# A change to a kernel

A Trainium2 kernel in Tile. Each change is traced through the code before it is run; then its result is given, and at the end why.

## The inputs

From the reference program:

~~~python
D_MODEL = 2048
BATCH = 1
SEQ = 256
DEPTH = 1
D_MIX = D_MODEL
ATTN_WIDTH = D_MIX // 2
HGRN_WIDTH = D_MIX - ATTN_WIDTH
ATTN_HEAD_DIM = 128
N_ATTN_HEADS = ATTN_WIDTH // ATTN_HEAD_DIM
HGRN_HEAD_DIM = 128
N_HGRN_HEADS = HGRN_WIDTH // HGRN_HEAD_DIM
IN_COLS = 3 * ATTN_WIDTH + 4 * HGRN_WIDTH
MOBA_BLOCK = 256
MOBA_TOPK = 3
MOBA_Q_BLOCK = 64
HGRN_CHUNK = 64
N_GROUPS = 4
EXPERTS_PER_GROUP = 4
N_EXPERTS = N_GROUPS * EXPERTS_PER_GROUP
TOPK_IN_GROUP = 2
D_EXPERT = D_MODEL // 2
RMS_EPS = 1e-6
kernel_name = "hymba_moba_hgrn2_hmoe_block"
_drawn_inputs = setup_inputs
def setup_inputs(seed: int = 0) -> dict:
    key = jax.random.key(seed)
    ks = jax.random.split(key, 16)
    f32 = jnp.float32
    def nrm(k, shape, scale):
        return jax.random.normal(k, shape, f32) * scale
    return {
        "x": nrm(ks[0], (BATCH, SEQ, D_MODEL), 1.0),
        "norm_mix_g": 1.0 + nrm(ks[1], (DEPTH, D_MODEL), 0.02),
        "w_in": nrm(ks[2], (DEPTH, D_MODEL, IN_COLS), D_MODEL ** -0.5),
        "hgrn_lb_logits": nrm(ks[3], (DEPTH + 1, HGRN_WIDTH), 0.5),
        "hgrn_out_norm_g": 1.0 + nrm(ks[4], (DEPTH, HGRN_HEAD_DIM), 0.02),
        "w_out": nrm(ks[5], (DEPTH, D_MIX, D_MODEL), D_MIX ** -0.5),
        "norm_ffn_g": 1.0 + nrm(ks[6], (DEPTH, D_MODEL), 0.02),
        "w_group_router": nrm(ks[7], (DEPTH, D_MODEL, N_GROUPS), D_MODEL ** -0.5),
        "b_group_router": nrm(ks[8], (DEPTH, N_GROUPS), 0.01),
        "w_expert_router": nrm(ks[9], (DEPTH, N_GROUPS, D_MODEL, EXPERTS_PER_GROUP), D_MODEL ** -0.5),
        "b_expert_router": nrm(ks[10], (DEPTH, N_GROUPS, EXPERTS_PER_GROUP), 0.01),
        "w_gate": nrm(ks[11], (DEPTH, N_EXPERTS, D_MODEL, D_EXPERT), D_MODEL ** -0.5),
        "w_up": nrm(ks[12], (DEPTH, N_EXPERTS, D_MODEL, D_EXPERT), D_MODEL ** -0.5),
        "w_down": nrm(ks[13], (DEPTH, N_EXPERTS, D_EXPERT, D_MODEL), D_EXPERT ** -0.5),
        "final_norm_g": 1.0 + nrm(ks[14], (D_MODEL,), 0.02),
    }
def setup_inputs(seed=0):
    import zlib
    import numpy as np
    out = dict(_drawn_inputs(seed))
    spreads = {}
    factors = {'hgrn_out_norm_g': 3.393,
     'b_group_router': 6.41,
     'b_expert_router': 21.365,
     'final_norm_g': 7.759,
     'norm_ffn_g': 4.038}
    for name, (base, spread) in spreads.items():
        noise = np.random.default_rng([zlib.crc32(name.encode()), seed]).standard_normal(out[name].shape)
        drawn = base * np.exp(spread * noise) if base else spread * noise
        out[name] = __import__('jax').numpy.asarray(drawn.astype(out[name].dtype))
    for name, factor in factors.items():
        out[name] = (out[name] * factor).astype(out[name].dtype)
    return out
~~~

## The kernel

This version passes the check below.

~~~python
from collections import deque
from contextlib import ExitStack
import concourse.bass as bass
import concourse.tile as tile
from concourse import mybir
from concourse.bass import ds
from concourse._compat import with_exitstack
F32 = mybir.dt.float32
F32R = mybir.dt.float32r
BF16 = mybir.dt.bfloat16
I32 = mybir.dt.int32
U8 = mybir.dt.uint8
AF = mybir.ActivationFunctionType
ALU = mybir.AluOpType
AX = mybir.AxisListType
PSUM = bass.MemoryType.PSUM
P = 128
T = 256
NT = 2
D = 2048
NC = D // P
H = 8
DH = 128
NG = 4
NE = 16
DE = 1024
CAP = 64
EPS = 1e-6
SCALE = DH ** -0.5
FAR = 1000.0
LEVELS = (1, 2, 4, 8, 16, 32, 64)
@with_exitstack
def hybrid_block_kernel(
    ctx: ExitStack,
    tc: tile.TileContext,
    x, norm_mix_g, w_in, hgrn_lb_logits, hgrn_out_norm_g, w_out, norm_ffn_g,
    w_group_router, b_group_router, w_expert_router, b_expert_router,
    w_gate, w_up, w_down, final_norm_g,
    out,
):
    nc = tc.nc
    mm = nc.tensor.matmul
    V = nc.vector
    S = nc.scalar
    cst = ctx.enter_context(tc.tile_pool(name="cst", bufs=1, side="left"))
    xpool = ctx.enter_context(tc.tile_pool(name="xpool", bufs=1, side="left"))
    cm = tc.alloc_tile_pool(name="cm", bufs=1, side="right")
    arena = ctx.enter_context(tc.tile_pool(name="arena", bufs=1, side="left"))
    pm = tc.alloc_tile_pool(name="pm", bufs=1, space=PSUM)
    def area(s, shape, dtype=F32, name="ar"):
        return arena.tile(shape, dtype, name=name, tag=f"a{s}")
    def pair(s, name):
        t = area(s, [P, 2, 1024], name=name)
        return t[:, 0], t[:, 1]
    def pbig():
        return pm.tile([P, 1024], F32, name="pp", tag="pp", bufs=2)
    def psmall():
        return pm.tile([P, 512], F32, name="pw", tag="pw", bufs=3)
    w_in_v = w_in[0].rearrange("(c p) f -> p c f", p=P)
    w_out_v = w_out[0].rearrange("(c p) f -> p c f", p=P)
    in_cols = []
    for g in range(2):
        in_cols += [1024 + 512 * g, 512 * g, 2048 + 512 * g]
    for g in range(2):
        in_cols += [4096 + 512 * g, 3072 + 512 * g, 5120 + 512 * g, 6144 + 512 * g]
    wseq = [(w_in_v, c, 4, col) for col in in_cols for c in range(0, NC, 4)]
    half0 = [(512 * b, 512) for b in range(4)]
    half1 = half0[:3] + [(1536, 256), (1792, 256)]
    for c0, blocks in ((0, half0), (8, half1)):
        wseq += [(w_out_v, c0 + c, 2048 // w, col) for col, w in blocks
                 for c in range(0, 8, 2048 // w)]
    raws = {}
    lastraw = None
    def issue_raw(i):
        nonlocal lastraw
        if i < len(wseq):
            src, c, k, col = wseq[i]
            w = 2048 // k
            raw = area(17 + i % 2, [P, k, w], name="raw")
            for h in ((0, k // 2), (k // 2, k)) if i == 0 else ((0, k),):
                lastraw = nc.sync.dma_start(
                    out=raw[:, h[0]:h[1]], in_=src[:, c + h[0]:c + h[1], col:col + w]).ins
            raws[i] = raw
    X = xpool.tile([P, NT, D], F32, name="X")
    xv = x[0].rearrange("(n p) d -> p n d", p=P)
    grow = cm.tile([16, P], F32, name="grow")
    S.dma_start(out=grow, in_=norm_mix_g.rearrange("o (c p) -> (o c) p", p=P))
    rows = cm.tile([32, P], F32, name="rows")
    frow = cst.tile([16, P], F32, name="frow")
    def load_x(q):
        nc.sync.dma_start(out=X[:, :, q * 512:(q + 1) * 512], in_=xv[:, :, q * 512:(q + 1) * 512])
    load_x(0)
    issue_raw(0)
    load_x(1)
    issue_raw(1)
    load_x(2)
    load_x(3)
    S.dma_start(out=rows[0:16], in_=norm_ffn_g.rearrange("o (c p) -> (o c) p", p=P))
    S.dma_start(out=rows[16:32], in_=hgrn_lb_logits.rearrange("a (h p) -> (a h) p", p=P))
    S.dma_start(out=frow, in_=final_norm_g.rearrange("(c p) -> c p", p=P))
    ident = cst.tile([P, P], F32, name="ident")
    nc.gpsimd.memset(ident, 1.0)
    nc.gpsimd.affine_select(out=ident, in_=ident, compare_op=ALU.is_equal, fill=0.0,
                            base=0, pattern=[[-1, P]], channel_multiplier=1)
    ones_f = cm.tile([P, 1], F32, name="ones_f")
    nc.gpsimd.memset(ones_f, 1.0)
    masks = {}
    for m in LEVELS[:5]:
        nb = 64 // m
        mf = cm.tile([P, nb, m], F32, name="mf", tag="mf", bufs=2)
        nc.gpsimd.memset(mf, 1.0)
        nc.gpsimd.affine_select(out=mf, in_=mf, compare_op=ALU.is_ge, fill=0.0, base=0,
                                pattern=[[-2 * m, nb], [0, m]], channel_multiplier=1)
        nc.gpsimd.affine_select(out=mf, in_=mf, compare_op=ALU.is_ge, fill=0.0, base=m - 1,
                                pattern=[[2 * m, nb], [0, m]], channel_multiplier=-1)
        mk = cm.tile([P, nb, m], U8, name=f"mask{m}")
        nc.gpsimd.tensor_copy(mk, mf)
        masks[m] = mk
    dist0 = cm.tile([P, P], F32, name="dist0")
    dist1 = cm.tile([P, T], F32, name="dist1")
    for dt_, n in ((dist0, 0), (dist1, 1)):
        w = P * (n + 1)
        nc.gpsimd.iota(dt_, pattern=[[1, w]], base=-P * n, channel_multiplier=-1,
                       allow_small_or_imprecise_dtypes=True)
        nc.gpsimd.affine_select(out=dt_, in_=dt_, compare_op=ALU.is_ge, fill=-1e37,
                                base=P * n, pattern=[[-1, w]], channel_multiplier=1)
    slot = cst.tile([P, P], F32, name="slot")
    nc.gpsimd.iota(slot.rearrange("p (a s) -> p a s", a=2), pattern=[[0, 2], [1, CAP]],
                   base=-int(FAR), channel_multiplier=0, allow_small_or_imprecise_dtypes=True)
    before = cst.tile([P, P], BF16, name="before")
    nc.gpsimd.memset(before, 1.0)
    nc.gpsimd.affine_select(out=before, in_=before, compare_op=ALU.is_ge, fill=0.0,
                            base=-1, pattern=[[1, P]], channel_multiplier=-1)
    ones = cst.tile([P, P], BF16, name="ones")
    nc.gpsimd.memset(ones, 1.0)
    fold = cst.tile([P, 20], F32, name="fold")
    nc.gpsimd.memset(fold, 0.0)
    for j in range(4):
        nc.gpsimd.affine_select(out=fold, in_=fold, compare_op=ALU.not_equal, fill=1.0,
                                base=-32 * j, pattern=[[-1, 20]], channel_multiplier=1)
    rev = cst.tile([P, 4], F32, name="rev")
    nc.gpsimd.iota(rev, pattern=[[-1, 4]], base=4, channel_multiplier=0,
                   allow_small_or_imprecise_dtypes=True)
    ssq = cst.tile([P, NT, 5], F32, name="ssq")
    rf = cst.tile([P, NT], F32, name="rf")
    nc.gpsimd.memset(rf, 1.0)
    rin = cm.tile([P, NT], F32, name="rin")
    def rstd(dst, src, width):
        V.tensor_scalar(dst, src, 1.0 / width, EPS, ALU.mult, ALU.add)
        V.reciprocal(dst, dst)
        S.activation(dst, dst, AF.Sqrt)
    hTh = [area(0 + i, [P, 8, T], F32R, name="hTh") for i in range(2)]
    hTl = [area(2 + i, [P, 8, T], F32R, name="hTl") for i in range(2)]
    oTh = [area(4 + i, [P, 8, T], F32R, name="oTh") for i in range(2)]
    oTl = [area(6 + i, [P, 8, T], F32R, name="oTl") for i in range(2)]
    cols = cst.tile([P, 48], F32, name="cols")
    gmix = cols[:, 0:16]
    gffn = cols[:, 16:32]
    def columns(dst, src, k):
        pc = psmall()
        nc.tensor.transpose(pc[:, :k], src, ident[:k, :k])
        V.tensor_copy(dst, pc[:, :k])
    columns(gmix, grow, 16)
    bgq = deque()
    def step(k=1):
        while k and bgq:
            try:
                next(bgq[0])
                k -= 1
            except StopIteration:
                bgq.popleft()
    def drain():
        while bgq:
            step()
    pieces = [(e, kind, i) for e in range(NE) for kind in range(3) for i in range(8)]
    first = [15, 16, 10, 11, 0, 1, 2, 3, 12, 13, 9, 14, 8, 4, 6, 17, 18, 5, 7, 19, 20, 21]
    NSLOT = len(first)
    alias = first[13:16]
    cycle = [s for s in first if s not in alias]
    loaded = {}
    nxt = 0
    def slot_of(idx):
        return first[idx] if idx < NSLOT else cycle[(idx - NSLOT) % len(cycle)]
    def load():
        nonlocal nxt
        e, kind, i = pieces[nxt]
        wt = area(slot_of(nxt), [P, 2048], name="wt")
        if kind < 2:
            src = (w_gate, w_up)[kind][0, e].rearrange("(c p) f -> p c f", p=P)
            nc.sync.dma_start(out=wt.rearrange("p (a b) -> p a b", a=2),
                              in_=src[:, 2 * i:2 * i + 2, :])
        elif e < NE - 1:
            nc.sync.dma_start(out=wt, in_=w_down[0, e, i * P:(i + 1) * P, :])
        else:
            b, hf = i // 2, i % 2
            k = 4 if b < 3 else 2
            for a in range(0, 4, k):
                r0 = (hf * 4 + a) * P
                nc.sync.dma_start(
                    out=wt.rearrange("p (a b) -> p a b", a=4)[:, a:a + k],
                    in_=w_down[0, e, r0:r0 + k * P, b * 512:(b + 1) * 512].rearrange(
                        "(c p) f -> p c f", p=P))
        loaded[nxt] = wt
        nxt += 1
    unit = 0
    ahead = {12, 20, 100, 104}
    ahead |= {112 + u for u in (1, 3, 6, 8, 11, 13, 16, 18, 21, 23, 26, 30)}
    def units():
        nonlocal unit
        i = unit // 2
        raw = raws.pop(i)
        k = raw.shape[1] // 2
        for hf in range(2):
            t = area(19 + unit % 3, [P, 2, k, 1024 // k], F32R, name="whl")
            S.activation(t[:, 0], raw[:, k * hf:k * hf + k], AF.Copy)
            V.tensor_tensor(t[:, 1], raw[:, k * hf:k * hf + k], t[:, 0].bitcast(F32),
                            ALU.subtract)
            if hf == 1:
                issue_raw(i + 2)
            if unit in ahead:
                with tc.issue_after(lastraw):
                    load()
            unit += 1
            yield t[:, 0], t[:, 1]
    def proj_t(hook=None):
        pp = pbig()
        for c4 in range(0, NC, 4):
            for c2, (hi, lo) in enumerate(units()):
                c = c4 + 2 * c2
                if hook:
                    hook(c)
                for k in range(2):
                    ah, al = hTh[c // 8][:, c % 8 + k], hTl[c // 8][:, c % 8 + k]
                    for j in range(4):
                        cs = slice(j * P, (j + 1) * P)
                        o = pp[:, j * T:(j + 1) * T]
                        st = c == 0 and k == 0
                        sp = c == NC - 2 and k == 1
                        mm(o, hi[:, k, cs], ah, start=st and j % 2 == 0, stop=False,
                           skip_group_check=True)
                        mm(o, hi[:, k, cs], al, start=False, stop=False, skip_group_check=True)
                        mm(o, lo[:, k, cs], ah, start=False, stop=sp, skip_group_check=True)
                step()
        return pp.rearrange("p (h t) -> p h t", h=4)
    def proj_n(aTh, aTl, c0=0, c1=NC, w=512):
        pp = pbig().rearrange("p (n f) -> p n f", n=2)[:, :, 0:w]
        c = c0
        while c < c1:
            for hi, lo in units():
                for k in range(1024 // w):
                    for n in range(NT):
                        ts = slice(n * P, (n + 1) * P)
                        ah, al = aTh[c // 8][:, c % 8, ts], aTl[c // 8][:, c % 8, ts]
                        mm(pp[:, n], ah, hi[:, k], start=c == c0, stop=False)
                        mm(pp[:, n], ah, lo[:, k], start=False, stop=False)
                        mm(pp[:, n], al, hi[:, k], start=False, stop=c == c1 - 1)
                    c += 1
                step()
        return pp
    h_last = [None]
    def h_chunks(c):
        pt = psmall().rearrange("p (k t) -> p k t", k=2)
        for k in range(2):
            for n in range(NT):
                nc.tensor.transpose(pt[:, k, n * P:(n + 1) * P],
                                    X[:, n, (c + k) * P:(c + k + 1) * P], ident)
        for k in range(2):
            dh, dl = hTh[c // 8][:, c % 8 + k], hTl[c // 8][:, c % 8 + k]
            h_last[0] = S.activation(dh, pt[:, k], AF.Copy, scale=gmix[:, c + k:c + k + 1]).ins
            V.scalar_tensor_tensor(dl, pt[:, k], gmix[:, c + k:c + k + 1], dh.bitcast(F32),
                                   ALU.mult, ALU.subtract)
    rB = cm.tile([P, T], F32, name="rB")
    dg = cm.tile([P, NT, P], F32, name="dg")
    lb = cm.tile([P, H], F32, name="lb")
    lbc = cm.tile([P, H], F32, name="lbc")
    gno = cm.tile([P, DH], F32, name="gno")
    bias = cst.tile([P, 20], F32, name="bias")
    wr = cm.tile([P, NC, 32], F32, name="wr")
    nc.gpsimd.memset(wr, 0.0)
    gfr = cm.tile([P, NC], F32, name="gfr")
    def early():
        for i in range(4):
            for n in range(NT):
                with tc.issue_after(h_last[0]):
                    jk = cst.tile([P, 512], BF16, name="jk", tag="jk", bufs=1)
                    S.activation(jk, X[:, n, i * 512:(i + 1) * 512], AF.Square,
                                 accum_out=ssq[:, n, i:i + 1])
        V.tensor_reduce(rin, ssq[:, :, 0:4], AX.X, ALU.add)
        rstd(rin, rin, D)
        yield
        for n in range(NT):
            V.tensor_scalar(dg[:, n], ident, rin[:, n:n + 1], None, ALU.mult)
        pr_ = psmall()
        mm(pr_[:, :T], ones_f.to_broadcast([P, P]), dg.rearrange("p n t -> p (n t)"), start=True, stop=True)
        V.tensor_copy(rB, pr_[:, :T])
        yield
        columns(cols[:, 16:48], rows, 32)
        lbm = cm.tile([P, H], F32, name="lbm")
        lbe = cm.tile([P, 2, H], F32, name="lbe")
        V.tensor_tensor(lbm, cols[:, 32:40], cols[:, 40:48], ALU.max)
        for a in range(2):
            V.tensor_tensor(lbe[:, a], cols[:, 32 + 8 * a:40 + 8 * a], lbm, ALU.subtract)
        S.activation(lbe, lbe, AF.Exp)
        V.tensor_tensor(lbm, lbe[:, 0], lbe[:, 1], ALU.add)
        V.reciprocal(lbm, lbm)
        V.tensor_tensor(lb, lbe[:, 0], lbm, ALU.mult)
        V.tensor_scalar(lbc, lb, -1.0, 1.0, ALU.mult, ALU.add)
        yield
        with tc.issue_after(lastraw):
            nc.sync.dma_start(out=gno, in_=hgrn_out_norm_g[0:1, :].to_broadcast([P, DH]))
            nc.sync.dma_start(out=bias[:, :NE], in_=b_expert_router.rearrange(
                "o g e -> o (g e)").to_broadcast([P, NE]))
            nc.sync.dma_start(out=bias[:, NE:],
                              in_=b_group_router[0:1, :].to_broadcast([P, NG]))
        yield
        for col, w in half1:
            j, c = w // P, col // P
            with tc.issue_after(lastraw):
                nc.sync.dma_start(out=gfr[:, c:c + j], in_=norm_ffn_g[0, col:col + w].rearrange(
                    "(p j) -> p j", j=j))
                nc.sync.dma_start(out=wr[:, c:c + j, NE:NE + NG],
                                  in_=w_group_router[0, col:col + w, :].rearrange(
                                      "(p j) g -> p j g", j=j))
                for g in range(NG):
                    nc.sync.dma_start(
                        out=wr[:, c:c + j, 4 * g:4 * g + 4],
                        in_=w_expert_router[0, g, col:col + w, :].rearrange(
                            "(p j) e -> p j e", j=j))
            yield
        V.tensor_tensor(wr, wr, gfr.unsqueeze(2).to_broadcast([P, NC, 32]), ALU.mult)
        yield
    rBh = rB.unsqueeze(1).to_broadcast([P, 4, T])
    def hgrn(f, k, q, AT, sc, later):
        for h2 in range(2):
            pa = psmall().rearrange("p (a t) -> p a t", a=4)
            for a in range(4):
                h, n = 2 * h2 + a // 2, a % 2
                ts = slice(n * P, (n + 1) * P)
                mm(pa[:, a], k[:, h, ts], q[:, h, ts], start=True, stop=True)
            V.tensor_tensor(AT[:, 2 * h2:2 * h2 + 2].rearrange("p h n t -> p (h n) t"), pa,
                            ident.unsqueeze(1).to_broadcast([P, 4, P]), ALU.mult)
        V.tensor_tensor(q, q, f, ALU.mult)
        yield
        G = f
        go = 0
        for m in LEVELS:
            pa = psmall().rearrange("p (a j) -> p a j", a=8)
            for h in range(4):
                for n in range(NT):
                    ts = slice(n * P, (n + 1) * P)
                    if m < 32:
                        mm(pa[:, 2 * h + n], k[:, h, ts],
                           q[:, h, ts].rearrange("p (b z m) -> p b z m", z=2, m=m)[:, :, 1],
                           start=True, stop=True)
                    else:
                        for s in range(0, P, 2 * m):
                            c = n * P + s
                            mm(pa[s:s + m, 2 * h + n, 0:m], k[:, h, c:c + m],
                               q[:, h, c + m:c + 2 * m], start=True, stop=True)
            nbt = T // (2 * m)
            Gp = G.rearrange("p h (b z) -> p (h b) z", z=2)
            kk = k.rearrange("p h (b z m) -> p (h b) z m", z=2, m=m)
            qq = q.rearrange("p h (b z m) -> p (h b) z m", z=2, m=m)
            V.tensor_tensor(qq[:, :, 1], qq[:, :, 1],
                            Gp[:, :, 0:1].to_broadcast([P, 4 * nbt, m]), ALU.mult)
            V.tensor_tensor(kk[:, :, 0], kk[:, :, 0],
                            Gp[:, :, 1:2].to_broadcast([P, 4 * nbt, m]), ALU.mult)
            if m < 64:
                G2 = sc[:, go:go + 4 * nbt].rearrange("p (h b) -> p h b", h=4)
                go += 4 * nbt
                V.tensor_tensor(G2.rearrange("p h b -> p (h b)"), Gp[:, :, 0], Gp[:, :, 1],
                                ALU.mult)
                G = G2
            if m < 32:
                V.copy_predicated(
                    AT.rearrange("p h n (b z m) -> p (h n) b z m", z=2, m=m)[:, :, :, 1],
                    masks[m].unsqueeze(1).to_broadcast([P, 8, 64 // m, m]),
                    pa.rearrange("p a (b m) -> p a b m", m=m))
            else:
                for s in range(0, P, 2 * m):
                    V.tensor_copy(AT.rearrange("p h n t -> p (h n) t")[s:s + m, :, s + m:s + 2 * m],
                                  pa[s:s + m, :, 0:m])
            yield
        off = sc[:, 1024:1536].rearrange("p (h t) -> p h t", h=4)
        pa = psmall().rearrange("p (h t) -> p h t", h=4)
        for h in range(4):
            mm(pa[:, h], k[:, h, 0:P], q[:, h, P:T], start=True, stop=True)
        S.activation(off, pa, AF.Copy)
        yield
        while "vv" not in later:
            yield
        vv = later["vv"]
        o = later["o_"]
        os_ = cm.tile([P, NT, 4], F32, name="os", tag="os", bufs=2)
        for n in range(NT):
            po = psmall().rearrange("p (h e) -> p h e", h=4)
            for h in range(4):
                hs = slice(h * DH, (h + 1) * DH)
                mm(po[:, h], AT[:, h, n], vv[:, n, hs], start=True, stop=n == 0)
                if n == 1:
                    mm(po[:, h], off[:, h], vv[:, 0, hs], start=False, stop=True)
            S.activation(o[:, n], po, AF.Copy)
            for h in range(4):
                jk = cm.tile([P, DH], BF16, name="jko", tag="jko", bufs=2)
                S.activation(jk, po[:, h], AF.Square, accum_out=os_[:, n, h:h + 1])
            yield
        rstd(os_, os_, DH)
        for n in range(NT):
            for h in range(4):
                V.scalar_tensor_tensor(o[:, n, h], o[:, n, h], os_[:, n, h:h + 1], gno,
                                       ALU.mult, ALU.mult)
        later["o"] = o
        yield
    def gate_out(g, sg, later):
        og = later["o"]
        V.tensor_tensor(og, og, sg.rearrange("p n (h e) -> p n h e", h=4), ALU.mult)
        yield
        for h2 in range(2):
            pt = psmall().rearrange("p (h t) -> p h t", h=2)
            for k in range(2):
                for n in range(NT):
                    nc.tensor.transpose(pt[:, k, n * P:(n + 1) * P], og[:, n, 2 * h2 + k], ident)
            cs = slice(4 * g + 2 * h2, 4 * g + 2 * h2 + 2)
            S.activation(oTh[1][:, cs], pt, AF.Copy)
            V.tensor_tensor(oTl[1][:, cs], pt, oTh[1][:, cs].bitcast(F32), ALU.subtract)
            yield
    def attention(g, qT, kT, s1, sc, later):
        s0 = sc[:, 0:512].rearrange("p (h t) -> p h t", h=4)
        slopes = [2.0 ** (-8.0 * (4 * g + h + 1) / H) / SCALE for h in range(4)]
        pa = psmall().rearrange("p (h t) -> p h t", h=4)
        for h in range(4):
            mm(pa[:, h], qT[:, h, 0:P], kT[:, h, 0:P], start=True, stop=True)
        for h in range(4):
            V.scalar_tensor_tensor(s0[:, h], dist0, slopes[h], pa[:, h], ALU.mult, ALU.add)
        yield
        for h2 in range(2):
            pa = psmall().rearrange("p (h t) -> p h t", h=2)
            for k in range(2):
                h = 2 * h2 + k
                mm(pa[:, k], qT[:, h, P:T], kT[:, h], start=True, stop=True)
            for k in range(2):
                h = 2 * h2 + k
                V.scalar_tensor_tensor(s1[:, h], dist1, slopes[h], pa[:, k], ALU.mult, ALU.add)
            yield
        mx = cm.tile([P, 8], F32, name="mx", tag="mx", bufs=2)
        sm = cm.tile([P, 8], F32, name="sm", tag="sm", bufs=2)
        V.tensor_reduce(mx[:, 0:4], s0, AX.X, ALU.max)
        V.tensor_reduce(mx[:, 4:8], s1, AX.X, ALU.max)
        V.tensor_scalar(mx, mx, -SCALE, None, ALU.mult)
        for n, s in ((0, s0), (1, s1)):
            for h in range(4):
                i = 4 * n + h
                S.activation(s[:, h], s[:, h], AF.Exp, bias=mx[:, i:i + 1], scale=SCALE,
                             accum_out=sm[:, i:i + 1])
        yield
        V.reciprocal(sm, sm)
        for n, s in ((0, s0), (1, s1)):
            for h in range(4):
                i = 4 * n + h
                V.tensor_scalar(s[:, h], s[:, h], sm[:, i:i + 1], None, ALU.mult)
        yield
        while "vA" not in later:
            yield
        vA = later["vA"]
        for h2 in range(2):
            po = psmall().rearrange("p (h t) -> p h t", h=2)
            for k in range(2):
                h = 2 * h2 + k
                pT = sc[:, 512 + 384 * h:896 + 384 * h].rearrange("p (b t) -> p b t", b=3)
                pa = psmall().rearrange("p (b t) -> p b t", b=4)
                nc.tensor.transpose(pa[:, 0], s0[:, h], ident)
                nc.tensor.transpose(pa[:, 1], s1[:, h, 0:P], ident)
                nc.tensor.transpose(pa[:, 2], s1[:, h, P:T], ident)
                S.activation(pT, pa[:, 0:3], AF.Copy)
                yield
                hs = slice(h * DH, (h + 1) * DH)
                mm(po[:, k], vA[:, 0, hs], pT[:, 0:2].rearrange("p b t -> p (b t)"),
                   start=k == 0, stop=False, skip_group_check=True)
                mm(po[:, k, P:T], vA[:, 1, hs], pT[:, 2], start=False, stop=k == 1,
                   skip_group_check=True)
            cs = slice(4 * g + 2 * h2, 4 * g + 2 * h2 + 2)
            S.activation(oTh[0][:, cs], po, AF.Copy)
            V.tensor_tensor(oTl[0][:, cs], po, oTh[0][:, cs].bitcast(F32), ALU.subtract)
            yield
    def heads(t):
        return t.rearrange("p (h t) -> p h t", h=4)
    def tiles(t):
        return t.rearrange("p (n f) -> p n f", n=NT)
    def att_block(g, a, hook=None):
        later = {}
        kT, qT = map(heads, pair(a[0], "kq"))
        vA, s1 = pair(a[1], "vs")
        vA, s1 = tiles(vA), heads(s1)
        ps = proj_t(hook)
        if hook:
            bgq.append(early())
            step(2)
        V.tensor_tensor(kT, ps, rBh, ALU.mult)
        ps = proj_t()
        V.tensor_tensor(qT, ps, rBh, ALU.mult)
        bgq.append(attention(g, qT, kT, s1, area(a[2], [P, 2048], name="asc"), later))
        ps = proj_n(hTh, hTl)
        for n in range(NT):
            S.activation(vA[:, n], ps[:, n], AF.Copy, scale=rin[:, n:n + 1])
        later["vA"] = vA
    def rec_block(g, a):
        later = {}
        f, k = map(heads, pair(a[0], "fk"))
        ps = proj_t()
        V.tensor_tensor(f, ps, rBh, ALU.mult)
        S.activation(f, f, AF.Sigmoid)
        for h in range(4):
            hh = 4 * g + h
            V.tensor_scalar(f[:, h], f[:, h], lbc[:, hh:hh + 1], lb[:, hh:hh + 1],
                            ALU.mult, ALU.add)
        V.tensor_scalar(k, f, -1.0, 1.0, ALU.mult, ALU.add)
        ps = proj_t()
        q, qs = map(heads, pair(a[1], "qq"))
        V.tensor_tensor(q, ps, rBh, ALU.mult)
        S.activation(qs, q, AF.Sigmoid)
        V.tensor_tensor(q, q, qs, ALU.mult)
        AT, vv = pair(a[2], "av")
        AT = AT.rearrange("p (h n t) -> p h n t", h=4, n=NT)
        vv = tiles(vv)
        o, sg = pair(a[3], "os")
        later["o_"] = o.rearrange("p (n h e) -> p n h e", n=NT, h=4)
        bgq.append(hgrn(f, k, q, AT, area(a[4], [P, 1536], name="rsc"), later))
        ps = proj_n(hTh, hTl)
        for n in range(NT):
            S.activation(vv[:, n], ps[:, n], AF.Copy, scale=rin[:, n:n + 1])
        later["vv"] = vv
        ps = proj_n(hTh, hTl)
        sg = tiles(sg)
        for n in range(NT):
            S.activation(sg[:, n], ps[:, n], AF.Sigmoid, scale=rin[:, n:n + 1])
            V.scalar_tensor_tensor(sg[:, n], ps[:, n], rin[:, n:n + 1], sg[:, n],
                                   ALU.mult, ALU.mult)
        bgq.append(gate_out(g, sg, later))
    att_block(0, (8, 9, 10), h_chunks)
    att_block(1, (11, 12, 13))
    rec_block(0, (14, 8, 9, 10, 11))
    rec_block(1, (12, 13, 14, 8, 9))
    pl = pm.tile([P, T], F32, name="pl")
    x2 = X
    def out_block(b, col, w, pp, last):
        bs = slice(col, col + w)
        for n in range(NT):
            V.tensor_tensor(x2[:, n, bs], x2[:, n, bs], pp[:, n], ALU.add)
            if last:
                jk = cst.tile([P, 512], BF16, name="jk", tag="jk", bufs=1)
                S.activation(jk[:, 0:w], x2[:, n, bs], AF.Square, accum_out=ssq[:, n, b:b + 1])
        yield
        if not last:
            return
        k = w // P
        for n in range(NT):
            xT = cm.tile([P, 4, P], F32, name="xT")
            pt = psmall().rearrange("p (j t) -> p j t", j=4)
            for j in range(k):
                nc.tensor.transpose(
                    pt[:, j], x2[:, n, bs].rearrange("p (q j) -> p j q", j=k)[:, j], ident)
            V.tensor_copy(xT[:, 0:k], pt[:, 0:k])
            yield
            for j in range(k):
                mm(pl[32 * j:32 * j + 32, n * P:(n + 1) * P], wr[:, col // P + j], xT[:, j],
                   start=b == 0 and n == 0, stop=b == (4 if j < 2 else 2),
                   skip_group_check=True)
            yield
    for hf, blocks in ((0, half0), (1, half1)):
        for b, (col, w) in enumerate(blocks):
            pp = proj_n(oTh, oTl, 8 * hf, 8 * hf + 8, w)
            bgq.append(out_block(b, col, w, pp, hf == 1))
        if hf == 0:
            S.activation(rf[:, 0:1], rf[:, 0:1], AF.Sqrt)
    drain()
    while nxt < NSLOT:
        load()
    lt = dg.rearrange("p n t -> p (n t)")
    V.tensor_copy(lt, pl)
    plt = psmall()[:, :40].rearrange("p (n e) -> p n e", n=NT)
    for n in range(NT):
        mm(plt[:, n], lt[:, n * P:(n + 1) * P], fold, start=True, stop=True)
    r2 = cst.tile([P, NT], F32, name="r2")
    V.tensor_reduce(r2, ssq, AX.X, ALU.add)
    rstd(r2, r2, D)
    Z = cst.tile([P, 5, NT, 4], F32, name="Z")
    for n in range(NT):
        V.scalar_tensor_tensor(Z[:, :, n], plt[:, n].rearrange("p (g e) -> p g e", g=5),
                               r2[:, n:n + 1], bias.rearrange("p (g e) -> p g e", g=5),
                               ALU.mult, ALU.add)
    def first_max(dst, src, m, tmp, vm, k):
        V.tensor_reduce(m, src, AX.X, ALU.max)
        V.tensor_tensor(tmp, src, m.unsqueeze(2).to_broadcast([P, k, 4]), ALU.is_equal)
        V.tensor_tensor(tmp, tmp, rev.unsqueeze(1).to_broadcast([P, k, 4]), ALU.mult)
        V.tensor_reduce(vm, tmp, AX.X, ALU.max)
        V.tensor_tensor(dst, tmp, vm.unsqueeze(2).to_broadcast([P, k, 4]), ALU.is_equal)
    Zf = Z.rearrange("p g n e -> p (g n) e")
    ma = cst.tile([P, 10], F32, name="ma")
    mb = cst.tile([P, 8], F32, name="mb")
    vm = cst.tile([P, 10], F32, name="vm")
    tmp = cst.tile([P, 10, 4], F32, name="tmp")
    M1 = cst.tile([P, 10, 4], F32, name="M1")
    M2 = cst.tile([P, 8, 4], F32, name="M2")
    E2 = cst.tile([P, 8, 4], F32, name="E2")
    V.tensor_reduce(ma, Zf, AX.X, ALU.max)
    V.tensor_tensor(Zf, Zf, ma.unsqueeze(2).to_broadcast([P, 10, 4]), ALU.subtract)
    S.activation(Zf, Zf, AF.Exp)
    first_max(M1, Zf, ma, tmp, vm, 10)
    V.scalar_tensor_tensor(E2, M1[:, 0:8], -4.0, Zf[:, 0:8], ALU.mult, ALU.add)
    first_max(M2, E2, mb, tmp[:, 0:8], vm[:, 0:8], 8)
    V.tensor_tensor(M2, M2, M1[:, 0:8], ALU.add)
    gm = M1[:, 8:10].rearrange("p n g -> p g n").unsqueeze(3).to_broadcast([P, 4, NT, 4])
    selb = cst.tile([P, 4, NT, 4], BF16, name="selb")
    V.tensor_tensor(selb, M2.rearrange("p (g n) e -> p g n e", g=4), gm, ALU.mult)
    pr = psmall()[:, :48].rearrange("p (a g e) -> p a g e", a=3, g=4)
    mm(pr[:, 0], before, selb[:, :, 0], start=True, stop=True)
    mm(pr[:, 1], ones, selb[:, :, 0], start=True, stop=False)
    mm(pr[:, 1], before, selb[:, :, 1], start=False, stop=True)
    mm(pr[:, 2], ones, selb[:, :, 0], start=True, stop=False)
    mm(pr[:, 2], ones, selb[:, :, 1], start=False, stop=True)
    rk = cst.tile([P, NT, 4, 4], F32, name="rk")
    for n in range(NT):
        V.scalar_tensor_tensor(rk[:, n], selb[:, :, n], -FAR, pr[:, n], ALU.mult, ALU.add)
    rk = rk.rearrange("p n g e -> p n (g e)")
    gs = cst.tile([P, NT], F32, name="gs")
    fac = cst.tile([P, 8], F32, name="fac")
    comb = cst.tile([P, 4, NT, 4], F32, name="comb")
    over = cst.tile([P, NT, 4, 4], F32, name="over")
    cmax = cst.tile([P, 1], F32, name="cmax")
    cmaxi = cst.tile([1, 1], I32, name="cmaxi")
    def weights_of_routes():
        V.tensor_reduce(gs, Zf[:, 8:10], AX.X, ALU.add)
        V.reciprocal(gs, gs)
        V.tensor_tensor(gs, gs, ma[:, 8:10], ALU.mult)
        V.tensor_tensor(fac, ma[:, 0:8], mb, ALU.add)
        V.reciprocal(fac, fac)
        facv = fac.rearrange("p (g n) -> p g n", g=4)
        V.tensor_tensor(facv, facv, gs.unsqueeze(1).to_broadcast([P, 4, NT]), ALU.mult)
        V.tensor_tensor(E2, Zf[:, 0:8], M2, ALU.mult)
        V.tensor_tensor(E2, E2, fac.unsqueeze(2).to_broadcast([P, 8, 4]), ALU.mult)
        V.tensor_tensor(comb, E2.rearrange("p (g n) e -> p g n e", g=4), gm, ALU.mult)
        for n in range(NT):
            V.scalar_tensor_tensor(over[:, n], pr[:, n], float(CAP), comb[:, :, n],
                                   ALU.is_ge, ALU.mult)
        V.tensor_reduce(cmax, pr[:, 2].rearrange("p g e -> p (g e)"), AX.X, ALU.max)
        V.tensor_copy(cmaxi, cmax[:1])
    cm.release()
    pm.release()
    mp = tc.alloc_tile_pool(name="mp", bufs=1, side="right")
    pq = tc.alloc_tile_pool(name="pq", bufs=1, space=PSUM)
    def advance():
        if nxt < len(pieces):
            load()
    def piece(e, kind, i):
        return loaded.pop((e * 3 + kind) * 8 + i)
    def pscr(tag="psc"):
        return pq.tile([P, 512], F32, name=tag, tag=tag, bufs=2)
    def gather(e):
        pg = mp.tile([P, NT, CAP], F32, name="pg")
        for n in range(NT):
            V.tensor_scalar(pg[:, n], slot[:, :CAP], rk[:, n, e:e + 1], r2[:, n:n + 1],
                            ALU.is_equal, ALU.mult)
        xn = mp.tile([P, 2, 512], F32, name="xn")
        for j in range(2):
            ps = pscr()
            for n in range(NT):
                for z in range(2):
                    b = 2 * j + z
                    mm(ps[64 * z:64 * z + 64], pg[:, n], x2[:, n, b * 512:(b + 1) * 512],
                       start=n == 0, stop=n == 1)
            S.activation(xn[:, j], ps, AF.Copy)
        xg = mp.tile([P, NC, CAP], F32, name="xg")
        for j in range(2):
            pt = pscr("pt").rearrange("p (q z s) -> p q z s", q=4, z=2)
            for q in range(4):
                nc.tensor.transpose(pt[:, q].rearrange("p z s -> p (z s)"),
                                    xn[:, j, q * P:(q + 1) * P], ident)
            for z in range(2):
                c0 = (2 * j + z) * 4
                V.tensor_tensor(xg[:, c0:c0 + 4], pt[:, :, z],
                                gffn[:, c0:c0 + 4].unsqueeze(2).to_broadcast([P, 4, CAP]),
                                ALU.mult)
        return xg
    def scatter_matrix(e):
        pcm = mp.tile([P, NT, P], F32, name="pcm")
        for n in range(NT):
            V.tensor_scalar(pcm[:, n], slot, rk[:, n, e:e + 1], comb[:, e // 4, n, e % 4:e % 4 + 1],
                            ALU.is_equal, ALU.mult)
        pt = pscr("pt").rearrange("p (n s) -> p n s", n=4)
        for n in range(NT):
            nc.tensor.transpose(pt[:, n], pcm[:, n], ident)
        pT = mp.tile([P, NT, P], F32, name="pT")
        V.tensor_copy(pT, pt[:, 0:2])
        return pT
    acc = [None, None]
    def scatter(e, pT, osb):
        for blk in range(4):
            lo = 64 * (blk % 2)
            bs = slice(blk * 512, (blk + 1) * 512)
            for n in range(NT):
                ps = pscr()
                mm(ps, pT[lo:lo + 64, n], osb[lo:lo + 64, blk // 2], start=True, stop=True)
                V.tensor_tensor(acc[n][:, bs], x2[:, n, bs] if e == 0 else acc[n][:, bs], ps,
                                ALU.add)
    def stream(ps, xg, e, kind):
        for i in range(8):
            wt = piece(e, kind, i)
            for k in range(2):
                c = 2 * i + k
                for z in range(2):
                    o = k * 1024 + z * 512
                    mm(ps[64 * z:64 * z + 64], xg[:, c], wt[:, o:o + 512],
                       start=c == 0, stop=c == NC - 1)
            advance()
    out_v = out[0].rearrange("(n p) d -> p n d", p=P)
    fs = cst.tile([P, NT, 4], F32, name="fs")
    xg = gather(0)
    weights_of_routes()
    pend = None
    work = None
    for e in range(NE):
        ga = pq.tile([P, 512], F32, name="ga")
        up = pq.tile([P, 512], F32, name="up")
        stream(ga, xg, e, 0)
        stream(up, xg, e, 1)
        if e == 0:
            for n in range(NT):
                acc[n] = area(alias[n], [P, D], name=f"acc{n}")
            work = area(alias[2], [P, 2048], name="work")
            osb = work[:, 0:1024].rearrange("p (j f) -> p j f", j=2)
            hid = work[:, 1024:1536]
            hT = work[:, 1536:2048].rearrange("p (j s) -> p j s", j=4)
        S.activation(hid, ga, AF.Silu)
        V.tensor_tensor(hid, hid, up, ALU.mult)
        if pend is not None:
            scatter(*pend)
        pT = scatter_matrix(e)
        if e + 1 < NE:
            xg = gather(e + 1)
        pt = pscr("pt").rearrange("p (j s) -> p j s", j=4)
        for j in range(4):
            nc.tensor.transpose(pt[:, j], hid[:, j * P:(j + 1) * P], ident)
        V.tensor_copy(hT, pt)
        pd = pq.tile([P, 2, 512], F32, name="pd")
        if e < NE - 1:
            for i in range(8):
                wt = piece(e, 2, i)
                z, j = i // 4, i % 4
                for blk in range(4):
                    lo = 64 * (blk % 2)
                    mm(pd[lo:lo + 64, blk // 2], hT[:, j, z * 64:z * 64 + 64],
                       wt[:, blk * 512:(blk + 1) * 512], start=i == 0, stop=i == 7)
                advance()
            S.activation(osb, pd, AF.Copy)
            pend = (e, pT, osb)
    base = (NE - 1) * 24
    sl = [slot_of(base + i) for i in (3, 0, 1)]
    gf = area(sl[0], [P, D], name="gf")
    y = [area(sl[1 + n], [P, D], name=f"y{n}") for n in range(NT)]
    S.activation(rf[:, 0:1], rf[:, 0:1], AF.Sqrt)
    for q in range(4):
        ps = pscr("pt").rearrange("p (c f) -> p c f", c=4)
        for c in range(4):
            mm(ps[:, c], ident[0:16, 4 * q + c:4 * q + c + 1].to_broadcast([16, P]), frow,
               start=True, stop=True)
        S.activation(gf[:, q * 512:(q + 1) * 512], ps.rearrange("p c f -> p (c f)"), AF.Copy)
    osl = osb.rearrange("p j (k f) -> p (j k) f", k=2)
    for b in range(4):
        for hf in range(2):
            wt = piece(NE - 1, 2, 2 * b + hf).rearrange("p (c f) -> p c f", c=4)
            for j in range(4):
                for z in range(2):
                    mm(pd[64 * z:64 * z + 64, b % 2, 0:256], hT[:, j, hf * 64:hf * 64 + 64],
                       wt[:, j, z * 256:(z + 1) * 256], start=hf == 0 and j == 0,
                       stop=hf == 1 and j == 3)
        S.activation(osl[:, b], pd[:, b % 2, 0:256], AF.Copy)
        bs = slice(b * 512, (b + 1) * 512)
        for z in range(2):
            ps = pscr()
            zs = slice(b * 512 + z * 256, b * 512 + z * 256 + 256)
            for n in range(NT):
                mm(ps[:, n * 256:(n + 1) * 256], pT[64 * z:64 * z + 64, n],
                   osl[64 * z:64 * z + 64, b], start=True, stop=True)
            for n in range(NT):
                V.tensor_tensor(acc[n][:, zs], acc[n][:, zs], ps[:, n * 256:(n + 1) * 256],
                                ALU.add)
        for n in range(NT):
            jk = cst.tile([P, 512], BF16, name="jk", tag="jk", bufs=1)
            S.activation(jk, acc[n][:, bs], AF.Square, accum_out=fs[:, n, b:b + 1])
            (V if b == 3 else nc.gpsimd).tensor_tensor(y[n][:, bs], acc[n][:, bs], gf[:, bs],
                                                       ALU.mult)
    V.tensor_reduce(rf, fs, AX.X, ALU.add)
    rstd(rf, rf, D)
    for hf in range(2):
        hs = slice(hf * 1024, (hf + 1) * 1024)
        V.tensor_scalar(y[0][:, hs], y[0][:, hs], rf[:, 0:1], None, ALU.mult)
        S.activation(y[1][:, hs], y[1][:, hs], AF.Copy, scale=rf[:, 1:2])
        for n in range(NT):
            nc.sync.dma_start(out=out_v[:, n, hs], in_=y[n][:, hs])
    pq.release()
    mp.release()
    overv = over.rearrange("p n g e -> p n (g e)")
    nover = nc.values_load(cmaxi[:1, :1], min_val=0, max_val=T)
    with tc.If(nover > CAP):
        with tc.tile_pool(name="ovp", bufs=1, space=PSUM) as ovp:
            free = [s for s in range(NSLOT) if s not in alias + sl]
            h2T = [area(free.pop(), [P, 8, T], name="h2T") for _ in range(2)]
            oc = cst.tile([P, NT], F32, name="oc")
            for n in range(NT):
                xs = area(free.pop(), [P, D], name="xs")
                V.tensor_scalar(xs, x2[:, n], r2[:, n:n + 1], None, ALU.mult)
                for c in range(NC):
                    pt = ovp.tile([P, P], F32, name="pt", tag="pt", bufs=2)
                    nc.tensor.transpose(pt, xs[:, c * P:(c + 1) * P], ident)
                    V.tensor_scalar(h2T[c // 8][:, c % 8, n * P:(n + 1) * P], pt,
                                    gffn[:, c:c + 1], None, ALU.mult)
            hTo = area(free.pop(), [P, 8, T], name="hTo")
            hd = area(free.pop(), [P, NT, 512], name="hd")
            wts = [area(free.pop(), [P, 4, 512], name="wto") for _ in range(4)]
            yo = [area(free.pop(), [P, D], name="yo") for _ in range(NT)]
            with tc.For_i(0, NE, 1) as e:
                wi = 0
                def rows4(src, c, c0):
                    nonlocal wi
                    wt = wts[wi % 4]
                    wi += 1
                    nc.sync.dma_start(out=wt, in_=src[0, ds(e, 1), c * P:(c + 4) * P,
                                                      c0:c0 + 512].rearrange(
                        "o (c p) f -> p (o c) f", p=P))
                    return wt
                V.tensor_copy(oc, overv[:, :, ds(e, 1)].rearrange("p n o -> p (n o)"))
                for fb in range(2):
                    for kind, src in ((0, w_gate), (1, w_up)):
                        ps = ovp.tile([P, NT, 512], F32, name="ps", tag="ps", bufs=2)
                        for c in range(0, NC, 4):
                            wt = rows4(src, c, fb * 512)
                            for k in range(4):
                                for n in range(NT):
                                    mm(ps[:, n], h2T[c // 8][:, c % 8 + k, n * P:(n + 1) * P],
                                       wt[:, k], start=c + k == 0, stop=c + k == NC - 1)
                        if kind == 0:
                            S.activation(hd, ps, AF.Silu)
                        else:
                            V.tensor_tensor(hd, hd, ps, ALU.mult)
                    for j in range(4):
                        for n in range(NT):
                            pt = ovp.tile([P, P], F32, name="pt", tag="pt", bufs=2)
                            nc.tensor.transpose(pt, hd[:, n, j * P:(j + 1) * P], ident)
                            V.tensor_copy(hTo[:, 4 * fb + j, n * P:(n + 1) * P], pt)
                for b in range(4):
                    ps = ovp.tile([P, NT, 512], F32, name="ps", tag="ps", bufs=2)
                    for c in range(0, 8, 4):
                        wt = rows4(w_down, c, b * 512)
                        for k in range(4):
                            for n in range(NT):
                                mm(ps[:, n], hTo[:, c + k, n * P:(n + 1) * P], wt[:, k],
                                   start=c + k == 0, stop=c + k == 7)
                    for n in range(NT):
                        bs = slice(b * 512, (b + 1) * 512)
                        V.scalar_tensor_tensor(acc[n][:, bs], ps[:, n], oc[:, n:n + 1],
                                               acc[n][:, bs], ALU.mult, ALU.add)
            for n in range(NT):
                S.activation(yo[n], acc[n], AF.Square, accum_out=rf[:, n:n + 1])
                rstd(rf[:, n:n + 1], rf[:, n:n + 1], D)
                V.scalar_tensor_tensor(yo[n], acc[n], rf[:, n:n + 1], gf, ALU.mult, ALU.mult)
                nc.sync.dma_start(out=out_v[:, n], in_=yo[n])
_INS = ['x', 'norm_mix_g', 'w_in', 'hgrn_lb_logits', 'hgrn_out_norm_g', 'w_out', 'norm_ffn_g',
        'w_group_router', 'b_group_router', 'w_expert_router', 'b_expert_router',
        'w_gate', 'w_up', 'w_down', 'final_norm_g']
_OUTS = [((1, 256, 2048), 'float32')]
def kernel(**inputs):
    import numpy as _np
    import concourse.bacc as _bacc
    import concourse.tile as _tile
    from concourse import mybir as _mybir
    from concourse.bass_utils import run_bass_kernel_spmd as _run
    nc = _bacc.Bacc("TRN2", target_bir_lowering=False, num_devices=1)
    arrays, args = {}, []
    for name in _INS:
        a = _np.ascontiguousarray(inputs[name])
        arrays[f"in_{name}_dram"] = a
        args.append(nc.dram_tensor(f"in_{name}_dram", a.shape, _mybir.dt.from_np(a.dtype),
                                   kind="ExternalInput").ap())
    for i, (shape, dtype) in enumerate(_OUTS):
        dt = _mybir.dt.from_np(_np.dtype(dtype))
        args.append(nc.dram_tensor(f"out_{i}_dram", shape, dt, kind="ExternalOutput").ap())
    with _tile.TileContext(nc) as tc:
        hybrid_block_kernel(tc, *args)
    r = _run(nc, [arrays], core_ids=[0])
    got = tuple(r.results[0][f"out_{i}_dram"] for i in range(len(_OUTS)))
    return got[0]
~~~

## The check

Each version is built for the chip and then run in the instruction-level simulator with its race detector on. The run must end, and the outputs must be finite and agree with the reference within bounds. A version can fail by a data race, a semaphore race, a deadlock, NaN or inf, wrong values, a read of memory that it has not written, or a refusal by the build. The simulator fills memory that was never written with NaN and refuses most reads of bytes that still belong to an earlier tile. Tile gives a tile its slot at its first write; tiles of one tag take their slots in the order in which the code first writes them, while other ready work may be reordered; a deadlock over slots is found when the kernel is built. The race detector takes semaphore waits and drains, with what follows from them, as order. Queue order serves between TensorE's matmuls and transposes, except in the row-tile case below; on another engine it does not order a compute instruction's write after an earlier compute instruction's read, whatever the distance. It also counts as data races, when nothing orders them, two engines on one PSUM bank and 32-partition quadrant, reads included; two matmuls from different row tiles of one tiling mode into one bank and quadrant; and two Pool instructions in which different Q7 cores both read or both write the same 16 partitions, the cores being counted from each operand's start partition. A wait on an engine's compute instruction covers its earlier compute instructions. Most reads of SBUF or PSUM bytes last written under another tensor's name are refused, padding included.

## Change 1, to the kernel above

~~~diff
--- before.py
+++ after.py
@@ -217,6 +217,11 @@
                             ALU.subtract)
             if hf == 1:
                 issue_raw(i + 2)
+            if small and unit > 20:
+                with tc.issue_after(lastraw):
+                    small.popleft()()
+                if not small:
+                    V.tensor_tensor(wr, wr, gfr.unsqueeze(2).to_broadcast([P, NC, 32]), ALU.mult)
             if unit in ahead:
                 with tc.issue_after(lastraw):
                     load()
@@ -306,29 +311,20 @@
         V.tensor_tensor(lb, lbe[:, 0], lbm, ALU.mult)
         V.tensor_scalar(lbc, lb, -1.0, 1.0, ALU.mult, ALU.add)
         yield
-        with tc.issue_after(lastraw):
-            nc.sync.dma_start(out=gno, in_=hgrn_out_norm_g[0:1, :].to_broadcast([P, DH]))
-            nc.sync.dma_start(out=bias[:, :NE], in_=b_expert_router.rearrange(
-                "o g e -> o (g e)").to_broadcast([P, NE]))
-            nc.sync.dma_start(out=bias[:, NE:],
-                              in_=b_group_router[0:1, :].to_broadcast([P, NG]))
-        yield
-        for col, w in half1:
-            j, c = w // P, col // P
-            with tc.issue_after(lastraw):
-                nc.sync.dma_start(out=gfr[:, c:c + j], in_=norm_ffn_g[0, col:col + w].rearrange(
-                    "(p j) -> p j", j=j))
-                nc.sync.dma_start(out=wr[:, c:c + j, NE:NE + NG],
-                                  in_=w_group_router[0, col:col + w, :].rearrange(
-                                      "(p j) g -> p j g", j=j))
-                for g in range(NG):
-                    nc.sync.dma_start(
-                        out=wr[:, c:c + j, 4 * g:4 * g + 4],
-                        in_=w_expert_router[0, g, col:col + w, :].rearrange(
-                            "(p j) e -> p j e", j=j))
-            yield
-        V.tensor_tensor(wr, wr, gfr.unsqueeze(2).to_broadcast([P, NC, 32]), ALU.mult)
-        yield
+    small = deque()
+    def later_load(dst, src):
+        small.append(lambda: nc.sync.dma_start(out=dst, in_=src))
+    later_load(gno, hgrn_out_norm_g[0:1, :].to_broadcast([P, DH]))
+    later_load(bias[:, :NE], b_expert_router.rearrange("o g e -> o (g e)").to_broadcast([P, NE]))
+    later_load(bias[:, NE:], b_group_router[0:1, :].to_broadcast([P, NG]))
+    for col, w in half1:
+        j, c = w // P, col // P
+        later_load(gfr[:, c:c + j], norm_ffn_g[0, col:col + w].rearrange("(p j) -> p j", j=j))
+        later_load(wr[:, c:c + j, NE:NE + NG],
+                   w_group_router[0, col:col + w, :].rearrange("(p j) g -> p j g", j=j))
+        for g in range(NG):
+            later_load(wr[:, c:c + j, 4 * g:4 * g + 4],
+                       w_expert_router[0, g, col:col + w, :].rearrange("(p j) e -> p j e", j=j))
     rBh = rB.unsqueeze(1).to_broadcast([P, 4, T])
     def hgrn(f, k, q, AT, sc, later):
         for h2 in range(2):
@@ -714,6 +710,17 @@
             advance()
     out_v = out[0].rearrange("(n p) d -> p n d", p=P)
     fs = cst.tile([P, NT, 4], F32, name="fs")
+    def final_gain():
+        sl = [slot_of((NE - 1) * 24 + i) for i in (3, 0, 1)]
+        gf = area(sl[0], [P, D], name="gf")
+        y = [area(sl[1 + n], [P, D], name=f"y{n}") for n in range(NT)]
+        for q in range(4):
+            ps = pscr("pt").rearrange("p (c f) -> p c f", c=4)
+            for c in range(4):
+                mm(ps[:, c], ident[0:16, 4 * q + c:4 * q + c + 1].to_broadcast([16, P]), frow,
+                   start=True, stop=True)
+            S.activation(gf[:, q * 512:(q + 1) * 512], ps.rearrange("p c f -> p (c f)"), AF.Copy)
+        return sl, gf, y
     xg = gather(0)
     weights_of_routes()
     pend = None
@@ -722,6 +729,8 @@
         ga = pq.tile([P, 512], F32, name="ga")
         up = pq.tile([P, 512], F32, name="up")
         stream(ga, xg, e, 0)
+        if e == NE - 1:
+            sl, gf, y = final_gain()
         stream(up, xg, e, 1)
         if e == 0:
             for n in range(NT):
@@ -730,7 +739,10 @@
             osb = work[:, 0:1024].rearrange("p (j f) -> p j f", j=2)
             hid = work[:, 1024:1536]
             hT = work[:, 1536:2048].rearrange("p (j s) -> p j s", j=4)
-        S.activation(hid, ga, AF.Silu)
+        silu = S.activation(hid, ga, AF.Silu).ins
+        if e == NE - 1:
+            with tc.issue_after(silu):
+                S.activation(rf[:, 0:1], rf[:, 0:1], AF.Sqrt)
         V.tensor_tensor(hid, hid, up, ALU.mult)
         if pend is not None:
             scatter(*pend)
@@ -753,17 +765,6 @@
                 advance()
             S.activation(osb, pd, AF.Copy)
             pend = (e, pT, osb)
-    base = (NE - 1) * 24
-    sl = [slot_of(base + i) for i in (3, 0, 1)]
-    gf = area(sl[0], [P, D], name="gf")
-    y = [area(sl[1 + n], [P, D], name=f"y{n}") for n in range(NT)]
-    S.activation(rf[:, 0:1], rf[:, 0:1], AF.Sqrt)
-    for q in range(4):
-        ps = pscr("pt").rearrange("p (c f) -> p c f", c=4)
-        for c in range(4):
-            mm(ps[:, c], ident[0:16, 4 * q + c:4 * q + c + 1].to_broadcast([16, P]), frow,
-               start=True, stop=True)
-        S.activation(gf[:, q * 512:(q + 1) * 512], ps.rearrange("p c f -> p (c f)"), AF.Copy)
     osl = osb.rearrange("p j (k f) -> p (j k) f", k=2)
     for b in range(4):
         for hf in range(2):
~~~

### Trace

1. Hunks in order.
 - `units()`: pops one closure from `small` per unit once `unit > 20`; after the last pop it emits the `wr` by `gfr` multiply on VectorE.
 - `early()`: loses the loads of `gno`, `bias`, `gfr`, `wr`; they become closures in `small`.
 - `final_gain()`: new function holding the slot choice `sl`, tiles `gf` and `y`, four PSUM tiles of tag "pt", matmuls from `ident` and `frow`, and copies into `gf`.
 - Call of `final_gain()` at `e == NE - 1`, between the two `stream` calls.
 - `silu` is named, and the Sqrt on `rf[:, 0:1]` is queued after it.
 - The old block ahead of `osl` goes.

2. Is `small` bound before `units()` runs? The first trip of `units()` is in `att_block(0, ...)`, printed after the deque is filled. `units()` only calls methods on it, so no local rebinding occurs. `later_load` binds `dst` and `src` per call, so the late lambdas do not share a loop variable.

3. How many trips? Entries: 3 + 5 blocks × (2 + 4) = 33. Units 21 to 53 pop them; unit 21 loads `gno`, 22 and 23 the two parts of `bias`, unit 24 the first `gfr` part, unit 53 the last `wr` part. Each projection takes 4 raws × 2 = 8 units, so attention 0 is units 0–23, attention 1 is 24–47, and recurrent block 0 starts at 48. `gno` is first read in `hgrn`, appended after unit 63: written long before. `wr` is multiplied at unit 53 and first read in `out_block` with `last`, in the second half of the output projection. `nc.gpsimd.memset(wr, 0.0)` precedes all of the loads. Every byte of `gfr` is written: columns 0–3, 4–7, 8–11, 12–13, 14–15.

4. Can the multiply at unit 53 block the raw stream? The last small load is queued behind `lastraw`, raw 28, which reuses tag 17 after raw 26. The readers of raw 26 are the Copy and the subtract of units 52 and 53, both written before the multiply. Nothing they need waits for `wr`. The chain is one-way.

5. Does a shorter `early()` upset the background queue? It now has three yields. `step(2)` takes two; the third, with `lb` and `lbc`, runs in the next projection, ahead of `rec_block(0)`. Attention still starts at unit 16, and spins on `while "vA" not in later: yield` if needed. The arena tags 8–14 are therefore finished with as before, and loads at units 100 and 104 into tags 10 and 11 find their former owners already emitted.

6. Now `final_gain()`. Which slots does it take? `cycle` is `first` without 4, 6, 17: 19 entries, with positions 15, 16, 17, 18 holding 7, 19, 20, 21.
 - Piece 363: (363 − 22) % 19 = 341 − 323 = 18, slot 21, for `gf`.
 - Piece 360: 338 − 323 = 15, slot 7, for `y[0]`.
 - Piece 361: position 16, slot 19, for `y[1]`.

7. Is piece 363 the last owner of slot 21 when `gf` is first written? `nxt` is 22 after `while nxt < NSLOT: load()`, and each consumed piece calls `advance()` once, so consuming piece p loads piece p + 22. In `stream(ga, xg, 15, 0)`, consuming 360 loads 382 and consuming 361 loads 383. Piece 382: (382 − 22) % 19 = 360 − 342 = 18, slot 21. So tag a21 goes 363, 382, `gf`, in the order of the code, with bufs=1. Similarly 379 holds slot 7 and 380 holds slot 19.

8. When is piece 382 released? 382 = 360 + 16 + 6: kind 2, i = 6 of the last expert. It is read only in the final loop by `piece(NE - 1, 2, 2 * b + hf)` at b = 3, hf = 0. So the first `S.activation(gf[:, 0:512], ...)` must wait for those matmuls. Their stationary operand is `hT[:, j, hf * 64:hf * 64 + 64]`.

9. What does `hT` of expert 15 need? `V.tensor_copy(hT, pt)` with `pt = pscr("pt")`, written by four transposes of `hid`. The tag "pt" has `bufs=2`. Its first writes after the change, in code order at e = 15: `final_gain` q = 0, 1, 2, 3; then the `pt` in `scatter_matrix(15)`; then the `pt` for `hT` (`gather(16)` is not called). Before the change the four `final_gain` tiles came after the `hT` tile.

10. Follow the trips. q = 0 and q = 1 fill both "pt" slots with their matmuls. Each slot is freed only once its copy into `gf` has run. The q = 0 copy is the first write of `gf` and needs slot 21. q = 2 has no bank, nor has q = 3, so the `scatter_matrix` tile and the `hT` tile behind them in that tag have none either.
 The cycle: copy q = 0 waits for release of piece 382; that waits for the b = 3 matmuls; they wait for `hT`; `hT` waits for its "pt" tile; that waits behind q = 2 and q = 3; they wait for copies q = 0 and q = 1.

11. Can reordering break it? Tiles of one tag are first written in the order of the code, so the `hT` tile cannot overtake q = 2. The load of 382 precedes `gf` in the tag, and 382 cannot be released before its reads. Could the load of 382 be passed by `gf`? Same rule, no. The earlier code escaped since nothing the b = 3 matmuls need was queued behind the `gf` copies: `hT` was already made, and the final loop uses tag "psc".

12. Remaining places. The Sqrt after `silu` touches `rf[:, 0:1]`, set to 1.0 by a memset, and later overwritten by `V.tensor_reduce(rf, ...)`; Tile tracks that dependency. `y` tiles are only named in `final_gain()`, with first writes in the final loop after 379 and 380 are loaded; on their own they would only wait. `sl`, `gf`, `y` are returned, so later uses resolve. PSUM "pt" tiles are one bank each, unchanged in size.

13. Weighing: the load rework closes cleanly. The moved `gf` block makes a closed wait over slot 21 and the two "pt" banks on every schedule, and no data ever reaches a comparison. The forecast is a deadlock, found when the kernel is built.

Verdict before the run: it deadlocks (chance of passing: 4 in 100).

### Result

The version deadlocked.

~~~text
DeadlockException: Deadlock detected!
Tile pt_7624 (needed by I-7625, InstMatmult from kernel.py::720) is waiting for a slot of tag 'pt' (without tag= or offset=, a tile's tag is its name) of pool 'pq' (bufs=2); all of that tag's slots are held by pt_7612, pt_7618.
Tile gf_7609 (needed by I-7617, InstActivation from kernel.py::722) is waiting for a slot of tag 'a21' of pool 'arena' (bufs=1); all of that tag's slots are held by wt_7575.
If the tiles on a line above must be live at the same time, raise bufs= for their tag or give some of them another tag.
  line 888, in kernel: with _tile.TileContext(nc) as tc:
~~~

## Trying a fix

Steps 7 to 10 found this fault: gf_7609 waits for wt_7575, piece 382 in a21, while pt_7612 and pt_7618 await copies into gf and bar pt_7624, q = 2. The early gf needs a slot last used by already consumed gate pieces.

~~~diff
--- before.py
+++ after.py
@@ -712,5 +712,5 @@
     fs = cst.tile([P, NT, 4], F32, name="fs")
     def final_gain():
-        sl = [slot_of((NE - 1) * 24 + i) for i in (3, 0, 1)]
+        sl = [slot_of((NE - 1) * 24 + i) for i in (5, 6, 7)]
         gf = area(sl[0], [P, D], name="gf")
         y = [area(sl[1 + n], [P, D], name=f"y{n}") for n in range(NT)]
~~~

Pieces 365, 366 and 367 use slots 16, 10 and 11. Their next owners would be 384 to 386, which do not exist, and stream(ga, ...) reads all three before final_gain(). So the gf copies can run and free both pt banks. Tile sizes are unchanged, and the overflow branch still has 16 free slots for 12 tiles. The remaining risk is a hidden race or deadlock in the reworked small loads, which looks small. Chance of passing: 90 in 100.

The patched version passed the check.

The patched version passed the check; it was not run on a chip. The patch cures the fault for the check: `gf` and both `y` tiles take slots whose last pieces `stream(ga, xg, 15, 0)` has read, and the early call of `final_gain()` stays. It adds no order and gives up no part of the change. The small-load and Sqrt hunks passed with it, but no run tested them alone.

## Why change 1 failed

The rule comes from the check's text: a tile gets its slot at its first write, and tiles of one tag are first written in code order. A tile that waits for a slot therefore holds back every later tile of its tag. Before the change, `(3, 0, 1)` was safe because the block followed the `hT` transposes, and the final loop's scratch uses "psc".

On a chip. The build stops while the instructions are being ordered, so no program exists and nothing reaches a chip.

The trace in hindsight. Step 10 decided it, with the slot arithmetic of steps 6 to 8: the message names the same two waits. The result bears out step 11, that reordering could not free the cycle. The patched version keeps the hunks of steps 2 to 5 and the Sqrt of step 12, and its pass agrees with them without testing them alone. No deciding step rested on left-out lines.

To carry over. When a block that writes a reused slot moves earlier, compute the slot's last owner and ask whether its readers need a tile that now stands behind the block in another shared tag.
